# A change to a kernel

A Trainium2 kernel in raw Bass. Each change is traced through the code before it is run; then its result is given, and at the end why.

## The inputs

From the reference program:

~~~python
D_MODEL = 1024
BATCH = 1
SEQ = 2048
DEPTH = 1
EPS = 1e-6
GLA_HEADS = 4
GLA_DK = 48
GLA_DV = 96
GLA_QK_WIDTH = GLA_HEADS * GLA_DK
GLA_WIDTH = GLA_HEADS * GLA_DV
GLA_RANK = 16
GLA_GATE_NORM = 16.0
GLA_CHUNK = 64
FOX_HEADS = 6
FOX_DH = 64
FOX_WIDTH = FOX_HEADS * FOX_DH
FOX_BLOCK = 128
MEM_LEN = 256
MEM_HEADS = 4
MEM_DH = 64
MEM_WIDTH = MEM_HEADS * MEM_DH
MIX_WIDTH = GLA_WIDTH + FOX_WIDTH + MEM_WIDTH
IN_SPLITS = (GLA_QK_WIDTH, GLA_QK_WIDTH, GLA_WIDTH, GLA_RANK, GLA_WIDTH,
             FOX_WIDTH, FOX_WIDTH, FOX_WIDTH, FOX_HEADS, FOX_WIDTH,
             MEM_WIDTH, MEM_WIDTH)
IN_COLS = sum(IN_SPLITS)
kernel_name = "hymba_gla_fox_memory_block"
_drawn_inputs = setup_inputs
def setup_inputs(seed: int = 0) -> dict:
    key = jax.random.key(seed)
    ks = jax.random.split(key, 14)
    f32 = jnp.float32
    nrm = lambda k, s: jax.random.normal(k, s, f32)
    return {
        "x": nrm(ks[0], (BATCH, SEQ, D_MODEL)),
        "mem": nrm(ks[1], (BATCH, MEM_LEN, D_MODEL)),
        "norm_g": 1.0 + 0.02 * nrm(ks[2], (DEPTH, D_MODEL)),
        "w_in": nrm(ks[3], (DEPTH, D_MODEL, IN_COLS)) * D_MODEL ** -0.5,
        "w_alpha_up": nrm(ks[4], (DEPTH, GLA_RANK, GLA_QK_WIDTH)) * GLA_RANK ** -0.5,
        "b_alpha": 0.1 * nrm(ks[5], (DEPTH, GLA_QK_WIDTH)),
        "b_forget": 2.0 + 0.5 * nrm(ks[6], (DEPTH, FOX_HEADS)),
        "gla_norm_g": 1.0 + 0.02 * nrm(ks[7], (DEPTH, GLA_DV)),
        "mem_norm_g": 1.0 + 0.02 * nrm(ks[8], (DEPTH, D_MODEL)),
        "w_mem_kv": nrm(ks[9], (DEPTH, D_MODEL, 2 * MEM_WIDTH)) * D_MODEL ** -0.5,
        "w_out": nrm(ks[10], (DEPTH, MIX_WIDTH, D_MODEL)) * MIX_WIDTH ** -0.5,
        "final_norm_g": 1.0 + 0.02 * nrm(ks[11], (D_MODEL,)),
    }
def setup_inputs(seed=0):
    import zlib
    import numpy as np
    out = dict(_drawn_inputs(seed))
    spreads = {}
    factors = {'norm_g': 3.728,
     'b_alpha': 3.483,
     'gla_norm_g': 8.0,
     'mem_norm_g': 8.0,
     'final_norm_g': 2.829}
    for name, (base, spread) in spreads.items():
        noise = np.random.default_rng([zlib.crc32(name.encode()), seed]).standard_normal(out[name].shape)
        drawn = base * np.exp(spread * noise) if base else spread * noise
        out[name] = __import__('jax').numpy.asarray(drawn.astype(out[name].dtype))
    for name, factor in factors.items():
        out[name] = (out[name] * factor).astype(out[name].dtype)
    return out
~~~

## The kernel

This version passes the check below. Parts that the changes do not touch are left out, as marked.

~~~python
import concourse.bass as bass
from concourse import mybir
from contextlib import ExitStack
F32 = mybir.dt.float32
F32R = mybir.dt.float32r
BF16 = mybir.dt.bfloat16
ALU = mybir.AluOpType
ACT = mybir.ActivationFunctionType
AX = mybir.AxisListType
P = 128
D = 1024
T = 2048
M = 256
KT = D // P
TT = T // P
EPS = 1e-6
CH = 512
NCH = T // CH
GLA_H, GLA_DK, GLA_DV, GLA_R, GLA_C, GLA_GATE = 4, 48, 96, 16, 64, 16.0
FOX_H, DH = 6, 64
MEM_H = 4
# ... lines 22 to 29 left out
HI, LO = 0, 1
PASSES = [(HI, HI), (HI, LO), (LO, HI)]
class Scratch:
    def __init__(self, nc):
        def dram(name, shape, dt):
            return nc.dram_tensor(name, shape, dt).ap()
        self.split = dram("scr_split", [NSPLIT, 2, P, T], F32)
        self.gates = dram("scr_gates", [NGATE, P, T], F32)
        self.raw = dram("scr_raw", [NRAW * P, T], F32)
        self.fox_v = dram("scr_fox_v", [FOX_H, P, TT, 2 * DH], F32)
        self.mem_k = dram("scr_mem_k", [2, 2, P, M], F32)
        self.mem_v = dram("scr_mem_v", [MEM_H, P, 2, 2 * DH], F32)
        self.lr = dram("scr_lr", [GLA_R, T], F32)
        self.gla_b = dram("scr_gla_b", [64 + GLA_DK, 2, T], F32)
# ... lines 44 to 52 stand in the diff
        self.nc.clear_and_free_semaphores(self.cleared)
        self.nc.all_engine_barrier()
    def sb(self, name, shape, dt=F32, side="left"):
        return self.ctx.enter_context(self.nc.sbuf_tensor(f"{self.tag}_{name}", shape, dt, side=side))
    def ps(self, name, shape, dt=F32):
        return self.ctx.enter_context(self.nc.psum_tensor(f"{self.tag}_{name}", shape, dt))
    def sem(self, name):
        if self.cleared is None:
            return self.ctx.enter_context(self.nc.semaphore(f"{self.tag}_{name}"))
        sem = self.nc.alloc_semaphore(f"{self.tag}_{name}")
        self.cleared.append(sem)
        return sem
class Constants:
    MADE = 9
    def __init__(self, nc, ctx):
        k = Pools(nc, ctx, "all")
        self.ident = k.sb("ident", [P, P])
        self.ident_b = k.sb("ident_b", [P, P], BF16)
        self.fox_mask = k.sb("fox_mask", [P, P], BF16)
        self.gla_mask = k.sb("gla_mask", [P, 4, P])
        self.made = k.sem("made")
# ... lines 74 to 90 left out
def memory_keys_values(nc, scr, consts, tokens, mem, mem_norm_g, w_mem_kv):
    ident = consts.ident
    MT = M // P
    KV = 2 * MEM_H * DH
    QUARTERS = 4
# ... lines 96 to 115 stand in the diff
            t, c = divmod(i, 2)
            return slice(4 * c, 4 * c + 4), slice(t * P, (t + 1) * P)
        with nc.Block() as block:
            @block.sync
            def _(sp):
                for t in range(MT):
                    sp.dma_start(x[:, t, :], mem[0, t * P:(t + 1) * P, :]).then_inc(x_loaded[t], 16)
# ... lines 123 to 126 left out
                                 ).then_inc(w_loaded[n], 16)
                tokens.first_loads(sp)
                sp.wait_ge(ev_lo, 1)
# ... lines 130 to 140 stand in the diff
                    act.wait_ge(x_loaded[t], 16)
                    if t:
                        act.wait_ge(squared, t)
                    nc.scalar.activation(sq[:, :], x[:, t, :], ACT.Square,
                                         accum_out=ss[:, t:t + 1]).then_inc(squared, 1)
                def weights_high(q):
                    act.wait_ge(w_loaded[2 * q // QUARTERS], 16)
                    ks = slice(QK * q, QK * (q + 1))
                    nc.scalar.activation(wp[HI][:, ks, :], w[:, ks, :], ACT.Copy).then_inc(w_hi, 1)
                for i in range(2 * MT):
# ... lines 151 to 155 left out
                    nc.scalar.activation(xT[HI][:, ks, cols], tps[i % 2][:, :, :], ACT.Copy).then_inc(hi_done, 1)
                tokens.squares(act, 0, 0)
                act.wait_ge(k_done, MT)
# ... lines 159 to 168 stand in the diff
                nc.vector.tensor_scalar(ms[:, :], ss[:, :], 1.0 / D, EPS, ALU.mult, ALU.add).then_inc(mean_done, 1)
                dve.wait_ge(g_loaded, 16)
                dve.wait_ge(rstd_done, 1)
                for t in range(MT):
                    dve.wait_ge(x_loaded[t], 16)
                    nc.vector.scalar_tensor_tensor(xn[:, t, :], x[:, t, :], rstd[:, t:t + 1], g[:, :],
                                                   ALU.mult, ALU.mult).then_inc(normed, 1)
                def weights_low(q):
                    dve.wait_ge(w_hi, q + 1)
                    ks = slice(QK * q, QK * (q + 1))
                    nc.vector.tensor_tensor(wp[LO][:, ks, :], w[:, ks, :], wp[HI][:, ks, :].bitcast(F32),
                                            ALU.subtract).then_inc(w_lo, 1)
                for i in range(2 * MT):
# ... lines 182 to 184 left out
                    dve.wait_ge(hi_done, i + 1)
                    ks, cols = columns(i)
                    nc.vector.tensor_tensor(xT[LO][:, ks, cols], tps[i % 2][:, :, :], xT[HI][:, ks, cols].bitcast(F32),
                                            ALU.subtract).then_inc(lo_done, 1)
                tokens.normalise(dve, 0, 0)
                dve.wait_ge(ev_hi, 1)
                nc.vector.tensor_tensor(kst[LO][:, :, :], kps[:, :, :], kst[HI][:, :, :].bitcast(F32),
# ... lines 192 to 201 stand in the diff
                pool.memset(half[:, :], -0.5).then_inc(filled, 1)
                pool.memset(tokens.half[:, :], -0.5).then_inc(filled, 1)
                pool.wait_ge(filled, 2)
                pool.wait_ge(mean_done, 1)
                nc.gpsimd.tensor_tensor(rstd[:, :], ms[:, :], half[:, :], ALU.pow).then_inc(rstd_done, 1)
                for kk in range(KT):
                    tokens.split_weights(pool, kk)
                    if kk == KT // 2 - 1:
                        tokens.rstds(pool, 0, 0)
                    if kk == KT - 2:
                        tokens.rstds(pool, 0, 1)
            @block.tensor
            def _(pe):
                pe.wait_ge(consts.made, consts.MADE)
                for i in range(2 * MT):
                    t, c = divmod(i, 2)
                    pe.wait_ge(normed, t + 1)
                    if i >= 2:
                        pe.wait_ge(lo_done, i - 1)
                    for j in range(4):
                        kk = 4 * c + j
                        mm = nc.tensor.transpose(tps[c][:, j, :], xn[:, t, kk * P:(kk + 1) * P], ident[:, :])
                    mm.then_inc(transposed, 1)
                pe.wait_ge(lo_done, 2 * MT)
                for i in range(MT):
                    for kk in range(KT):
                        pe.wait_ge(w_lo, kk // QK + 1)
                        for n, (a, b) in enumerate(PASSES):
                            mm = nc.tensor.matmul(kps[:, i, :], wp[a][:, kk, i * P:(i + 1) * P], xT[b][:, kk, :],
                                                  start=(kk == 0 and n == 0), stop=(kk == KT - 1 and n == 2))
                    mm.then_inc(k_done, 1)
                tokens.transposes(pe, 0, 0, first=True)
                for t in range(MT):
                    for kk in range(KT):
                        for n, (a, b) in enumerate(PASSES):
# ... lines 237 to 243 stand in the diff
        self.nc, self.scr, self.ident, self.norm_g, self.w_tok = nc, scr, ident, norm_g, w_tok
        self.x_t = x[0].rearrange("(t p) d -> t p d", p=P)
        k, r = Pools(nc, ctx, "tok"), Pools(nc, ctx_steps, "tok")
        self.g = r.sb("g", [P, D], side="right")
        self.xin = opening.raw_weights
        self.xn = r.sb("xn", [P, D], side="right")
        self.ssq, self.mean, self.rstd, self.half = (r.sb(n, [P, 1], side="right") for n in ("ssq", "mean", "rstd", "half"))
# ... lines 251 to 265 stand in the diff
            if t == 0:
                sp.dma_start(self.g[:, :], self.norm_g[0].partition_broadcast(P)).then_inc(self.g_loaded, 16)
        for kk in range(KT):
            if kk >= self.RAW:
                sp.wait_ge(self.w_lo, kk - self.RAW + 1)
            sp.dma_start(self.w_raw[kk % self.RAW][:, :], self.w_tok[:, kk, :]
                         ).then_inc(self.w_loaded[kk % self.RAW], 16)
    def split_weights(self, pool, kk):
        raw, hi = self.w_raw[kk % self.RAW], self.w[HI][:, kk, :]
        pool.wait_ge(self.w_loaded[kk % self.RAW], 16 * (kk // self.RAW + 1))
        pool.tensor_scalar(hi, raw[:, :], 1.0, 1.0, ALU.mult, ALU.mult).then_inc(self.w_hi, 1)
        pool.wait_ge(self.w_hi, kk + 1)
        pool.tensor_tensor(self.w[LO][:, kk, :], raw[:, :], hi.bitcast(F32), ALU.subtract).then_inc(self.w_lo, 1)
# ... lines 279 to 284 left out
    def rstds(self, pool, h, s):
        t = 2 * h + s
        pool.wait_ge(self.mean_done, t + 1)
        pool.wait_ge(self.normed, t)
        pool.tensor_tensor(self.rstd[:, :], self.mean[:, :], self.half[:, :], ALU.pow).then_inc(self.rstd_done, 1)
    def normalise(self, dve, h, s):
        t = 2 * h + s
        dve.wait_ge(self.squared, t + 1)
        dve.tensor_scalar(self.mean[:, :], self.ssq[:, :], 1.0 / D, EPS, ALU.mult, ALU.add).then_inc(self.mean_done, 1)
# ... lines 294 to 296 left out
        dve.scalar_tensor_tensor(self.xn[:, :], self.xin[s][:, :], self.rstd[:, :], self.g[:, :],
                                 ALU.mult, ALU.mult).then_inc(self.normed, 1)
    def transposes(self, pe, h, s, first=False):
        t = 2 * h + s
        pe.wait_ge(self.normed, t + 1)
        for c in range(2):
            if not first:
                pe.wait_ge(self.lo_done, 2 * t - 1 + c)
# ... lines 305 to 308 left out
    def high_part(self, act, h, s):
        t = 2 * h + s
        for c in range(2):
            act.wait_ge(self.transposed, 2 * t + c + 1)
            act.activation(self.slot[s][HI][:, 4 * c:4 * c + 4, :], self.tps[c][:, :, :], ACT.Copy
                           ).then_inc(self.hi_done, 1)
    def low_part(self, dve, h, s):
        t = 2 * h + s
        for c in range(2):
            dve.wait_ge(self.hi_done, 2 * t + c + 1)
            dve.tensor_tensor(self.slot[s][LO][:, 4 * c:4 * c + 4, :], self.tps[c][:, :, :],
                              self.slot[s][HI][:, 4 * c:4 * c + 4, :].bitcast(F32), ALU.subtract
                              ).then_inc(self.lo_done, 1)
def project_tokens(nc, scr, tk, hT, fglr, w_cols):
    V = FOX_H * DH
# ... lines 324 to 335 stand in the diff
            with eng.Fori(1, TT // 2 - 1) as h:
                for s in range(2):
                    step(h, s, True, True)
            step(TT // 2 - 1, 0, True, False)
            step(TT // 2 - 1, 1, False, False)
        with nc.Block() as block:
            @block.sync
            def _(sp):
                def store(t, s):
                    sp.wait_ge(v_lo, t + 1)
                    sp.dma_start(scr.fox_v[:, :, bass.ds(t, 1), :].rearrange("h p a c -> p h (a c)"),
                                 vst[s][:, :, :, :].rearrange("p h a c -> p h (a c)").bitcast(F32)).then_inc(v_stored[s], 16)
                def step(h, s, _, more):
                    t = 2 * h + s
                    if more:
# ... lines 351 to 367 stand in the diff
                    t = 2 * h + s
                    act.wait_ge(tk.hi_done, 2 * t + 2)
# ... lines 370 to 375 stand in the diff
                    if one_more:
                        act.wait_ge(multiplied, t)
                        act.wait_ge(kept_hi, t)
                        act.wait_ge(kept_lo, t)
                        tk.high_part(nc.scalar, h + s, 1 - s)
                    if two_more:
                        tk.squares(nc.scalar, h + 1, s)
# ... lines 383 to 389 stand in the diff
            @block.vector
            def _(dve):
                def step(h, s, one_more, two_more):
                    t = 2 * h + s
                    if one_more:
                        tk.low_part(nc.vector, h + s, 1 - s)
                    if two_more:
                        tk.normalise(nc.vector, h + 1, s)
                    dve.wait_ge(v_hi, t + 1)
                    nc.vector.tensor_copy(fglr[:, bass.ds(t, 1), :].rearrange("p a c -> p (a c)"),
# ... lines 400 to 405 stand in the diff
                def keep_low(h, s):
                    t = 2 * h + s
                    pool.wait_ge(tk.lo_done, 2 * t + 2)
                    pool.sem_inc(pool_goes, 1)
                    nc.gpsimd.tensor_copy(hT[LO][:, :, bass.ds(t * P, P)], slot[s][LO][:, :, :].bitcast(F32)
                                          ).then_inc(kept_lo, 1)
                keep_low(0, 0)
                def step(h, s, one_more, two_more):
                    if two_more:
                        tk.rstds(nc.gpsimd, h + 1, s)
                    if one_more:
# ... lines 417 to 422 stand in the diff
                    t = 2 * h + s
                    if one_more:
                        tk.transposes(nc.tensor, h + s, 1 - s)
                    pe.wait_ge(tk.lo_done, 2 * t + 2)
                    if isinstance(h, int) and h == 0:
                        pe.wait_ge(tk.w_lo, KT)
                    else:
                        pe.wait_ge(v_lo, t - 1)
                    for kk in range(KT):
                        for n, (a, b) in enumerate(PASSES):
                            mm = nc.tensor.matmul(mps[s][:, 0:TOK_C], slot[s][a][:, kk, :], w[b][:, kk, :],
# ... lines 434 to 439 stand in the diff
    UNITS = NCOL * NCH
    G0 = 34
    STEPS = T // P
    M0 = 71
    TURNS = MEM_H * NCH
# ... lines 445 to 448 left out
    def sends(cls, u):
        return 2 if cls.KINDS[u // NCH] == "split" else 1
# ... lines 451 to 461 left out
def columns_and_linear_attention(nc, scr, ident, gla_mask, opening, tk, hT, fglr, w_cols, b_forget, w_alpha_up, b_alpha,
# ... lines 463 to 473 left out
    Z_UNITS = {10 + 2 * g: g for g in range(NCH)}
    LR_UNIT, CLEAR_UNIT = 7, 24
    gs = 1.0 / GLA_GATE
    QT, MB = CH // P, M // P
    MSCALE = DH ** -0.5
    turns = [(2 * r + e, g) for r in range(MEM_H // 2) for g in range(NCH) for e in range(2)]
# ... lines 480 to 486 stand in the diff
        bup = [k.sb(f"bup{p}", [KR, 1]) for p in range(PAIRS)]
        gn = k.sb("gn", [P, 3])
# ... lines 489 to 495 stand in the diff
            rT, a_full = kr.sb("rT", [FGLR, T]), kr.sb("a", [FOX_H, T])
            parts = [kr.sb(f"part{i}", [FOX_H, T], F32R) for i in (HI, LO)]
            rps = kr.ps("rps", [P, T])
        f, a = rT[0:FOX_H, :], a_full[:, :]
        decay_ctx = ExitStack()
        with decay_ctx:
            kz = Pools(nc, decay_ctx, "decay")
# ... lines 503 to 505 left out
        with gla_ctx:
            kg = Pools(nc, gla_ctx, "gla")
# ... lines 508 to 517 left out
            kps, aps, ops, ots = (kg.ps(n, [P, CH]) for n in ("kps", "aps", "ops", "ots"))
            kvps = [kg.ps(f"kvps{e}", [P, CH]) for e in range(2)]
        mka, mkb, mv = ([k.sb(f"m{n}{h}", sh, F32R) for h in range(MEM_H)] for n, sh in (
            ("ka", [P, M]), ("kb", [P, M]), ("v", [P, M // P, 2 * DH])))
        mq = [k.sb(f"mq{s}", [P, CH], F32R) for s in range(2)]
        prob = [k.sb(f"prob{s}", [P, QT, M]) for s in range(2)]
        mgate, low, o = k.sb("mgate", [P, CH]), k.sb("low", [P, CH]), k.sb("o", [P, CH])
        pT = [[k.sb(f"pT{j}{i}", [P, CH], F32R) for i in (HI, LO)] for j in range(MB)]
        om = k.sb("om", [P, CH])
# ... lines 527 to 535 stand in the diff
            k.sem, ("pads w_loaded gn_loaded lr_loaded kept z_done z_abs z_min z_exp z_ln la_done b_done "
                    "b_stored cleared").split())
        (in_loaded0, in_loaded1, v_loaded0, v_loaded1, gate_loaded0, gate_loaded1, tail_done, ep_done, em_done, ee_done, vT_done, v_copied,
         qd_done, qpad_done, k_decayed, prep_done, kT_done, attn_done, kv_done, o_done, oT_done, k_copied, masked,
         state_done, squared, ms_done, rstd_done, on_done, gate_ready, mixed, mix_stored0,
         mix_stored1) = map(
            k.sem, ("in_loaded0 in_loaded1 v_loaded0 v_loaded1 gate_loaded0 gate_loaded1 tail_done ep_done em_done ee_done vT_done v_copied "
                    "qd_done qpad_done k_decayed prep_done kT_done attn_done kv_done o_done oT_done k_copied masked "
                    "state_done squared ms_done rstd_done on_done gate_ready mixed mix_stored0 "
                    "mix_stored1").split())
        (kv_loaded0, kv_loaded1, mq_loaded0, mq_loaded1, m_filled, m_scored, m_reduced, m_maxed, m_expd, m_inverted,
         m_normed, m_transposed, m_pt_hi, m_pt_lo, m_weighed, m_low, m_added, m_gate_loaded, m_gated) = map(
            k.sem, ("kv_loaded0 kv_loaded1 mq_loaded0 mq_loaded1 m_filled m_scored m_reduced m_maxed m_expd m_inverted "
# ... lines 549 to 553 left out
        cols_loaded, stored, m_stored = tk.cols_loaded, opening.stored, opening.memory_stored
# ... lines 555 to 559 left out
        with nc.Block() as block:
            @block.sync
            def _(sp):
                def load_inputs(n):
# ... lines 564 to 567 left out
                    else:
                        sp.wait_ge(cleared, CLEARS)
                        sp.wait_ge(b_stored, 16 * NCH)
                        for parity in range(2):
                            sp.wait_ge(stored[parity], CU.sent_before(4 * 6 + parity))
# ... lines 573 to 583 left out
                def load_gate(n):
                    if n >= 2:
                        sp.wait_ge(mixed, n - 1)
                    if n % NCH == 0:
                        last = NCH * (NRAW + 2) + n // NCH
                        sp.wait_ge(stored[last % 2], CU.sent_before(last + 2))
# ... lines 590 to 640 left out
                def open_first_head(n):
                    def send(dst, src):
                        sp.dma_start(dst.bitcast(F32), src).then_inc(opening.loaded, 16)
                    def split(tile, part):
                        return scr.split[tile, part, half(0), 0:CH]
# ... lines 646 to 729 left out
            def _(pe):
# ... lines 731 to 839 left out
                mm.then_inc(rows_t, 1)
                for u in range(CU.UNITS):
# ... lines 842 to 865 left out
                        memory_scores(t)
                    if c == 0:
# ... lines 868 to 876 stand in the diff
            @block.scalar
            def _(act):
# ... lines 879 to 898 left out
                def copy_values(n):
# ... lines 900 to 902 left out
                    nc.scalar.activation(vt[:, :], ots[:, 0:GV], ACT.Copy).then_inc(v_copied, 1)
                def copy_keys(n):
# ... lines 905 to 907 left out
                    nc.scalar.activation(kt[:, :], kps[:, 0:PAIRS * KR], ACT.Copy).then_inc(k_copied, 1)
# ... lines 909 to 917 left out
                def evacuate(u):
                    j, c = divmod(u, NCH)
                    s = u % 2
# ... lines 921 to 933 stand in the diff
                    if t >= 2:
                        act.wait_ge(m_added, t - 1)
                    nc.scalar.activation(low[half(e), :], mops[t % 2][half(1 - e), :], ACT.Copy).then_inc(m_low, 1)
                def memory_high(t):
                    for j in range(MB):
# ... lines 939 to 941 left out
                        nc.scalar.activation(pT[j][HI][:, :], mtps[j][:, :], ACT.Copy).then_inc(m_pt_hi, 1)
# ... lines 943 to 955 left out
                act.wait_ge(rows_t, 1)
                nc.scalar.activation(rT[:, :], rps[0:FGLR, :], ACT.Copy).then_inc(rows_copied, 1)
                act.wait_ge(dve_rows, 1)
                nc.scalar.activation(a, f, ACT.Abs).then_inc(act_rows, 1)
                act.wait_ge(act_rows, 1)
                nc.scalar.activation(a, a, ACT.Exp, scale=-1.0).then_inc(act_rows, 1)
                act.wait_ge(act_rows, 2)
                nc.scalar.activation(a, a, ACT.Ln, bias=1.0).then_inc(act_rows, 1)
# ... lines 964 to 987 left out
            def _(dve):
# ... lines 989 to 1017 left out
                def decayed_queries(n):
# ... lines 1019 to 1021 left out
                    nc.vector.scalar_tensor_tensor(qd[n % 2][:, :, :], q[n % 2][:, :, :], GLA_DK ** -0.5, ep[:, :, :],
                                                   ALU.mult, ALU.mult).then_inc(qd_done, 1)
# ... lines 1024 to 1026 left out
                    else:
                        dve.wait_ge(cleared, CLEARS)
# ... lines 1029 to 1031 left out
                def mask(n):
# ... lines 1033 to 1035 left out
                    nc.vector.tensor_tensor(am[:, :], aps[:, :], gla_mask[:, :, :].rearrange("p h t -> p (h t)"),
                                            ALU.mult).then_inc(masked, 1)
                def normalise(n):
                    dve.wait_ge(squared, GLA_H * (n + 1))
                    nc.vector.tensor_scalar(ms[:, :], ss[:, :], 1.0 / GLA_DV, EPS, ALU.mult, ALU.add).then_inc(ms_done, 1)
# ... lines 1041 to 1045 left out
                def advance_states(n):
# ... lines 1047 to 1050 left out
                    for e in range(2):
                        m = 2 * n + e
                        for p in range(PAIRS):
                            if m:
                                dve.wait_ge(state_done, 2 * PAIRS * (m - 1) + 2 * p + 2)
                            for h in range(2):
                                rows = slice(HB * h, HB * h + GLA_DK)
                                cols = slice(h * GLA_DV, (h + 1) * GLA_DV)
                                nc.vector.scalar_tensor_tensor(
# ... lines 1060 to 1062 left out
                                    ALU.mult, ALU.add).then_inc(state_done, 1)
                def gated(n):
# ... lines 1065 to 1068 left out
                    nc.vector.tensor_tensor(mx[n % 2][:, :, :], ots[:, 0:3 * P].rearrange("p (j t) -> p j t", t=P),
                                            gate[n % 2][:, :, :], ALU.mult).then_inc(mixed, 1)
                def evacuate(u):
                    j, c = divmod(u, NCH)
                    s = u % 2
                    if CU.KINDS[j] == "split":
# ... lines 1075 to 1087 stand in the diff
                    if t >= 2:
                        dve.wait_ge(m_gated, t // 2)
                    nc.vector.tensor_tensor(o[half(e), :], mops[t % 2][half(e), :], low[half(e), :], ALU.add
                                            ).then_inc(m_added, 1)
                def memory_low_part(t, j):
                    dve.wait_ge(m_pt_hi, MB * t + j + 1)
                    nc.vector.tensor_tensor(pT[j][LO][:, :], mtps[j][:, :], pT[j][HI][:, :].bitcast(F32), ALU.subtract
                                            ).then_inc(m_pt_lo, 1)
                def memory_maxima(t, n):
                    dve.wait_ge(m_scored, 2 * t + n + 1)
                    tiles = slice(2 * n, 2 * n + 2)
                    nc.vector.tensor_reduce(mx2[:, tiles], sps[n][:, :].rearrange("p (i c) -> p i c", c=M), AX.X, ALU.max
# ... lines 1100 to 1108 left out
                def forget_sums():
                    dve.wait_ge(act_rows, 3)
                    nc.vector.scalar_tensor_tensor(f, f, 0.0, a, ALU.min, ALU.subtract).then_inc(dve_rows, 1)
# ... lines 1112 to 1115 left out
                dve.wait_ge(rows_copied, 1)
                dve.wait_ge(bias_loaded, 16)
# ... lines 1118 to 1152 left out
            def _(pool):
                def split(j):
                    s = j % 2
                    pool.wait_ge(cols_loaded[s], 16 * (j // 2 + 1))
                    if j >= 2:
                        pool.wait_ge(projected, NCH * (j - 1))
                    nc.gpsimd.tensor_scalar(w[s][HI][:, :, :], w_raw[s][:, :, :], 1.0, 1.0, ALU.mult, ALU.mult
                                            ).then_inc(w_hi, 1)
                    pool.wait_ge(w_hi, j + 1)
                    nc.gpsimd.tensor_tensor(w[s][LO][:, :, :], w_raw[s][:, :, :], w[s][HI][:, :, :].bitcast(F32),
                                            ALU.subtract).then_inc(w_lo, 1)
# ... lines 1164 to 1189 left out
                def clear_tiles():
# ... lines 1191 to 1195 left out
                    for r in range(RING):
                        for p in range(PAIRS):
                            pool.memset(S[r][p][:, :], 0.0).then_inc(cleared, 1)
# ... lines 1199 to 1203 left out
                def gates(n):
# ... lines 1205 to 1207 left out
                    for j in range(3):
                        nc.gpsimd.tensor_scalar(gate[n % 2][:, j, :], gate[n % 2][:, j, :], gn[:, j:j + 1], 1.0,
                                                ALU.mult, ALU.mult).then_inc(gate_ready, 1)
                def decayed_keys(n):
# ... lines 1212 to 1215 left out
                    nc.gpsimd.tensor_tensor(kd[:, :, :], kk_[n % 2][:, :, :], em[:, :, :], ALU.mult).then_inc(k_decayed, 1)
                    pool.wait_ge(ee_done, n + 1)
                    nc.gpsimd.tensor_tensor(kte[:, :, :], kk_[n % 2][:, :, :], ee[:, :, :], ALU.mult).then_inc(k_decayed, 1)
# ... lines 1219 to 1225 left out
                def fill_opening():
                    pool.wait_ge(w_lo, NCOL)
# ... lines 1228 to 1232 left out
                    pool.memset(kb[DH:DH + 4, :].bitcast(F32), 1.0).then_inc(opening.filled, 1)
                    pool.wait_ge(opening.filled, 2)
                def clear_keys():
# ... lines 1236 to 1238 left out
                    for h in range(MEM_H):
                        pool.memset(mkb[h][half(1), :].bitcast(F32), 0.0).then_inc(m_filled, 1)
                    pool.wait_ge(m_filled, MEM_H)
                def memory_norm(t):
                    pool.wait_ge(m_inverted, t + 1)
                    for i in range(QT):
                        nc.gpsimd.tensor_scalar(prob[t % 2][:, i, :], prob[t % 2][:, i, :], rinv[t % 2][:, i:i + 1], 1.0,
                                                ALU.mult, ALU.mult).then_inc(m_normed, 1)
                def memory_output(n):
                    pool.wait_ge(m_gate_loaded, 16 * (n + 1))
                    pool.wait_ge(m_added, 2 * (n + 1))
# ... lines 1250 to 1256 stand in the diff
                    pool.memset(wup[p][:, :], 0.0).then_inc(pads, 1)
                    pool.memset(bup[p][:, :], 0.0).then_inc(pads, 1)
                pool.memset(minus_half[:, :], -0.5)
                forget_rows()
                reset_marks()
                for u in range(CU.UNITS):
                    j, c = divmod(u, NCH)
                    if c == 0 and j >= 1 and j + 1 < NCOL:
                        split(j + 1)
# ... lines 1266 to 1287 left out
class Ring:
    def __init__(self, it, per):
        self.it, self.per = it, per
    def at(self, n):
        return self.it * self.per + n
class Opening:
    TILES = ("qa", "qb", "ka", "kb", "v")
    LOADS = 9
    def __init__(self, nc, ctx):
        k = Pools(nc, ctx, "open")
        base = nc.sbuf_base
        self.tile = k.sb("tile", [P, len(self.TILES), CH], F32R)
        self.zeroed, self.filled, self.loaded = k.sem("zeroed"), k.sem("filled"), k.sem("loaded")
        self.raw_weights = [nc.alloc_sbuf_tensor_at(f"open_raw{s}", [P, D], F32, offset=base + 4 * D * s) for s in range(2)]
        self.stored, self.memory_stored = [k.sem(f"stored{s}") for s in range(2)], k.sem("memory_stored")
    def part(self, name):
        return self.tile[:, self.TILES.index(name), :]
    def values(self):
        return self.part("v").rearrange("p (b c) -> p b c", c=2 * DH)
class Head:
    def __init__(self, nc, ctx, scr, e, opening=None):
        self.scr, self.e, self.opening = scr, e, opening
        k = Pools(nc, ctx, f"fox{e}")
        self.n0 = 0 if opening is None else 1
        self.base = nc.sbuf_base
        self.tiles = {n: k.sb(n, [P, T - CH * self.n0], F32R) for n in ("qa", "qb", "ka", "kb")}
        self.v = k.sb("v", [P, TT - 4 * self.n0, 2 * DH], F32R)
        self.zeroed, self.filled = k.sem("zeroed"), k.sem("filled")
        self.loaded = [k.sem("loaded")] if opening is None else (
            [opening.loaded] + [k.sem(f"loaded{g}") for g in range(1, NCH)])
# ... lines 1318 to 1321 left out
    def values(self, c0, n=1):
# ... lines 1323 to 1328 left out
        zeroed, filled, before = self.zeroed, self.filled, c0 - self.n0
# ... lines 1330 to 1364 left out
def forgetting_attention(nc, scr, ident, ident_b, mask, opening, first, weights_out):
# ... lines 1366 to 1380 left out
    ctx = ExitStack()
    with ctx:
# ... lines 1383 to 1398 left out
        tps = [k.ps(f"tps{b}", [P, CH]) for b in range(3)]
# ... lines 1400 to 1406 left out
        gate_loaded, stored = (gate_loaded0, gate_loaded1), weights_out.heads_stored
# ... lines 1408 to 1429 left out
        with nc.Block() as block:
# ... lines 1431 to 1657 left out
            def _(pool):
# ... lines 1659 to 1665 left out
                def round_(r, last):
                    G = Ring(r, n_turns)
                    def diagonals(t):
                        parts, sums = rparts[t % 2], rinv[t % 2]
# ... lines 1670 to 1705 left out
class OutWeights:
    OWN = 3
    ORDER = [4 * g + a for g in reversed(range(NCH)) for a in range(TT // NCH)]
    def __init__(self, nc, ctx, scr, w_out, final_norm_g):
        self.nc, self.scr, self.w_out, self.final_norm_g = nc, scr, w_out, final_norm_g
        k = Pools(nc, ctx, "outw")
        self.g = k.sb("g", [P, D])
        self.raw = [k.sb(f"raw{s}", [P, D]) for s in range(self.OWN)]
        self.mix_raw = [k.sb(f"mix{s}", [P, MIX_T, P]) for s in range(2)]
        self.loaded, self.g_loaded = [k.sem(f"loaded{kk}") for kk in range(MIX_T)], k.sem("g_loaded")
        self.mix_loaded = [k.sem(f"mix_loaded{s}") for s in range(2)]
        self.heads_stored = [k.sem(f"heads_stored{s}") for s in range(2)]
# ... lines 1718 to 1725 left out
        for kk in range(self.OWN):
# ... lines 1727 to 1729 left out
def project_out(nc, out, x, weights, head_stores):
# ... lines 1731 to 1733 left out
    ORDER, w_raw, mix_raw, g = weights.ORDER, weights.raw, weights.mix_raw, weights.g
    LAST = TT - 1
    ctx = ExitStack()
    with ctx:
# ... lines 1738 to 1740 left out
        xin, y, o = ([k.sb(f"{n}{s}", [P, D]) for s in range(2)] for n in ("x", "y", "o"))
# ... lines 1742 to 1749 left out
        x_loaded, stored = (x_loaded0, x_loaded1), (stored0, stored1)
        def parts(n):
# ... lines 1752 to 1855 left out
def hymba_block(nc, out, x, mem, norm_g, w_cols, w_tok, w_alpha_up, b_alpha, b_forget, gla_norm_g, mem_norm_g,
                w_mem_kv, w_out, final_norm_g):
    scr = Scratch(nc)
    ctx = ExitStack()
    with ctx:
# ... lines 1861 to 1864 left out
        with h_ctx:
            steps_ctx = ExitStack()
            with steps_ctx:
                tokens = TokenStage(nc, h_ctx, steps_ctx, scr, ident, x, norm_g, w_tok, opening)
                memory_keys_values(nc, scr, consts, tokens, mem, mem_norm_g, w_mem_kv)
                kh = Pools(nc, h_ctx, "h")
                hT = [kh.sb(f"T{i}", [P, KT, T], F32R) for i in (HI, LO)]
# ... lines 1872 to 1908 left out
~~~

## The check

Each version is built for the chip and then run in the instruction-level simulator with its race detector on. The run must end, and the outputs must be finite and agree with the reference within bounds. A version can fail by a data race, a semaphore race, a deadlock, NaN or inf, wrong values, a read of memory that it has not written, or a refusal by the build. The simulator fills memory that was never written with NaN and refuses most reads of bytes that still belong to an earlier tile. The race detector takes semaphore waits and drains, with what follows from them, as order. Queue order serves between TensorE's matmuls and transposes, except in the row-tile case below; on another engine it does not order a compute instruction's write after an earlier compute instruction's read, whatever the distance. It also counts as data races, when nothing orders them, two engines on one PSUM bank and 32-partition quadrant, reads included; two matmuls from different row tiles of one tiling mode into one bank and quadrant; and two Pool instructions in which different Q7 cores both read or both write the same 16 partitions, the cores being counted from each operand's start partition. A wait on an engine's compute instruction covers its earlier compute instructions. Most reads of SBUF or PSUM bytes last written under another tensor's name are refused, padding included.

## Change 1, to the kernel above

~~~diff
--- before.py
+++ after.py
@@ -44,9 +44,9 @@
         self.crow = dram("scr_crow", [4, FOX_H, T], F32)
         self.mix = dram("scr_mix", [TT, P, MIX_T, P], F32)
 class Pools:
-    def __init__(self, nc, ctx, tag, clears=False):
+    def __init__(self, nc, ctx, tag, clears=False, cleared=None):
         self.nc, self.ctx, self.tag = nc, ctx, tag
-        self.cleared = [] if clears else None
+        self.cleared = [] if clears else cleared
         if clears:
             ctx.callback(self.clear)
     def clear(self):
@@ -96,20 +96,19 @@
     QK = KT // QUARTERS
     ctx = ExitStack()
     with ctx:
-        k = Pools(nc, ctx, "mem", clears=True)
+        k = Pools(nc, ctx, "mem", cleared=tokens.cleared)
         x, g, xn, sq = k.sb("x", [P, MT, D]), k.sb("g", [P, D]), k.sb("xn", [P, MT, D]), k.sb("sq", [P, D])
         xT = [k.sb(f"xT{i}", [P, KT, M], F32R) for i in (HI, LO)]
         w = k.sb("w", [P, KT, KV])
         wp = [k.sb(f"w{i}", [P, KT, KV], F32R) for i in (HI, LO)]
         kst = [k.sb(f"k{i}", [P, MT, M], F32R) for i in (HI, LO)]
-        vst = k.sb("v", [P, MT, MEM_H, 2, DH], F32R)
         ss, ms, rstd, half = (k.sb(n, [P, MT]) for n in ("ss", "ms", "rstd", "half"))
         tps = [k.ps(f"tps{i}", [P, 4, P]) for i in range(2)]
-        kps, vps = k.ps("kps", [P, MT, M]), k.ps("vps", [P, MT, M])
+        kps, vps = k.ps("kps", [P, MT, M]), tokens.vps
         x_loaded0, x_loaded1, g_loaded, w_loaded0, w_loaded1, filled, squared, mean_done, rstd_done, normed = map(
             k.sem, "x_loaded0 x_loaded1 g_loaded w_loaded0 w_loaded1 filled squared mean_done rstd_done normed".split())
-        transposed, hi_done, lo_done, w_hi, w_lo, k_done, v_done, ev_hi, ev_lo, stored = map(
-            k.sem, "transposed hi_done lo_done w_hi w_lo k_done v_done ev_hi ev_lo stored".split())
+        transposed, hi_done, lo_done, w_hi, w_lo, k_done, ev_hi, ev_lo, stored = map(
+            k.sem, "transposed hi_done lo_done w_hi w_lo k_done ev_hi ev_lo stored".split())
         x_loaded, w_loaded = (x_loaded0, x_loaded1), (w_loaded0, w_loaded1)
         half_k = KT // 2
         def columns(i):
@@ -130,11 +129,7 @@
                 for i in range(MT):
                     for part in (HI, LO):
                         sp.dma_start(scr.mem_k[i, part], kst[part][:, i, :].bitcast(F32)).then_inc(stored, 16)
-                for t in range(MT):
-                    sp.wait_ge(ev_lo, t + 2)
-                    sp.dma_start(scr.mem_v[:, :, t, :].rearrange("h p c -> p h c"),
-                                 vst[:, t, :, :, :].rearrange("p h a c -> p h (a c)").bitcast(F32)).then_inc(stored, 16)
-                sp.wait_ge(stored, 16 * 3 * MT)
+                sp.wait_ge(stored, 16 * 2 * MT)
             @block.scalar
             def _(act):
                 for t in range(MT):
@@ -159,10 +154,6 @@
                 nc.scalar.activation(kst[HI][:, :, :], kps[:, :, :], ACT.Copy).then_inc(ev_hi, 1)
                 tokens.high_part(act, 0, 0)
                 tokens.squares(act, 0, 1)
-                act.wait_ge(v_done, MT)
-                for t in range(MT):
-                    nc.scalar.activation(vst[:, t, :, HI, :], vps[:, t, :].rearrange("p (h c) -> p h c", c=DH),
-                                         ACT.Copy).then_inc(ev_hi, 1)
             @block.vector
             def _(dve):
                 dve.wait_ge(squared, MT)
@@ -192,10 +183,6 @@
                                         ALU.subtract).then_inc(ev_lo, 1)
                 tokens.low_part(dve, 0, 0)
                 tokens.normalise(dve, 0, 1)
-                dve.wait_ge(ev_hi, 1 + MT)
-                for t in range(MT):
-                    nc.vector.tensor_tensor(vst[:, t, :, LO, :], vps[:, t, :].rearrange("p (h c) -> p h c", c=DH),
-                                            vst[:, t, :, HI, :].bitcast(F32), ALU.subtract).then_inc(ev_lo, 1)
             @block.gpsimd
             def _(pool):
                 consts.make(pool)
@@ -237,7 +224,7 @@
                             mm = nc.tensor.matmul(vps[:, t, :], xT[a][:, kk, t * P:(t + 1) * P],
                                                   wp[b][:, kk, M:2 * M],
                                                   start=(kk == 0 and n == 0), stop=(kk == KT - 1 and n == 2))
-                    mm.then_inc(v_done, 1)
+                    mm.then_inc(tokens.memory_values, 1)
 class TokenStage:
     RAW = 4
     def __init__(self, nc, ctx, ctx_steps, scr, ident, x, norm_g, w_tok, opening):
@@ -251,15 +238,24 @@
         self.w_raw = [r.sb(f"wraw{s}", [P, TOK_C], side="right") for s in range(self.RAW)]
         self.w = [r.sb(f"w{i}", [P, KT, TOK_C], F32R, side="right") for i in (HI, LO)]
         self.slot = [[k.sb(f"slot{s}{i}", [P, KT, P], F32R) for i in (HI, LO)] for s in range(2)]
+        self.tps = [k.ps(f"tps{c}", [P, 4, P]) for c in range(2)]
         self.cols_loaded = [k.sem(f"cols_loaded{s}") for s in range(2)]
+        self.v_stored = [k.sem(f"v_stored{s}") for s in range(2)]
+        self.w_col_hi, self.w_col_lo, self.projected = k.sem("w_col_hi"), k.sem("w_col_lo"), k.sem("projected")
         k = Pools(nc, ctx_steps, "tok", clears=True)
-        self.tps = [k.ps(f"tps{c}", [P, 4, P]) for c in range(2)]
+        self.cleared = k.cleared
+        self.vps = k.ps("vps", [P, M // P, M])
+        self.memory_values, self.memory_hi, self.memory_lo = k.sem("memory_values"), k.sem("memory_hi"), k.sem("memory_lo")
         self.junk = k.ps("junk", [P, 2 * CH])
         (self.g_loaded, self.w_hi, self.w_lo, self.squared, self.mean_done, self.rstd_done, self.normed,
          self.transposed, self.hi_done, self.lo_done) = map(
             k.sem, "g_loaded w_hi w_lo squared mean_done rstd_done normed transposed hi_done lo_done".split())
         self.x_loaded = [k.sem(f"x_loaded{s}") for s in range(2)]
         self.w_loaded = [k.sem(f"w_loaded{s}") for s in range(self.RAW)]
+    def raw_column(self, s):
+        return self.xin[s][:, :].rearrange("p (k c) -> p k c", c=P)
+    def column_bank(self, s):
+        return self.tps[s][:, :, :].rearrange("p a c -> p (a c)")
     def first_loads(self, sp):
         for t in range(2):
             sp.dma_start(self.xin[t][:, :], self.x_t[t]).then_inc(self.x_loaded[t], 16)
@@ -324,12 +320,14 @@
     slot, w = tk.slot, tk.w
     ctx = ExitStack()
     with ctx:
-        k = Pools(nc, ctx, "tok2", clears=True)
+        k = Pools(nc, ctx, "tok2", cleared=tk.cleared)
         vst = [k.sb(f"vst{s}", [P, FOX_H, 2, DH], F32R) for s in range(2)]
         mps = [k.ps(f"mps{s}", [P, CH]) for s in range(2)]
-        (kept_hi, kept_lo, multiplied, v_hi, v_lo, v_stored0, v_stored1, pool_goes, act_goes) = map(
-            k.sem, "kept_hi kept_lo multiplied v_hi v_lo v_stored0 v_stored1 pool_goes act_goes".split())
-        v_stored = (v_stored0, v_stored1)
+        (kept_hi, kept_lo, multiplied, v_hi, v_lo, pool_goes, act_goes) = map(
+            k.sem, "kept_hi kept_lo multiplied v_hi v_lo pool_goes act_goes".split())
+        v_stored, MT = tk.v_stored, M // P
+        def memory_values(t):
+            return tk.vps[:, t, :].rearrange("p (h c) -> p h c", c=DH), vst[t][:, 0:MEM_H, :, :]
         def steps(eng, step):
             for t in (0, 1):
                 step(0, t, True, True)
@@ -351,17 +349,19 @@
                         sp.wait_ge(tk.normed, t + 1)
                         sp.dma_start(tk.xin[s][:, :], tk.x_t[bass.ds(t + 2, 1)].rearrange("a p d -> (a p) d")
                                      ).then_inc(tk.x_loaded[s], 16)
+                    if isinstance(h, int) and h == 0:
+                        sp.wait_ge(tk.memory_lo, s + 1)
+                        sp.dma_start(scr.mem_v[:, :, s, :].rearrange("h p c -> p h c"),
+                                     vst[s][:, 0:MEM_H, :, :].rearrange("p h a c -> p h (a c)").bitcast(F32)
+                                     ).then_inc(v_stored[s], 16)
+                    if isinstance(h, int) and h == TT // 2 - 1:
+                        sp.wait_ge(tk.normed, t + 1)
+                        sp.dma_start(tk.xin[s][:, :], w_cols[s].rearrange("p k c -> p (k c)")
+                                     ).then_inc(tk.cols_loaded[s], 16)
                     if not (isinstance(h, int) and t == 0):
                         store(t - 1, 1 - s)
                 steps(sp, step)
-                for s in range(2):
-                    if s:
-                        sp.wait_ge(tk.normed, TT)
-                    sp.dma_start(tk.xin[s][:, :], w_cols[s].rearrange("p k c -> p (k c)")
-                                 ).then_inc(tk.cols_loaded[s], 16)
                 store(TT - 1, 1)
-                for s in range(2):
-                    sp.wait_ge(v_stored[s], 16 * TT // 2)
             @block.scalar
             def _(act):
                 def keep_high(h, s):
@@ -370,6 +370,10 @@
                     act.sem_inc(act_goes, 1)
                     nc.scalar.activation(hT[HI][:, :, bass.ds(t * P, P)], slot[s][HI][:, :, :].bitcast(F32), ACT.Copy
                                          ).then_inc(kept_hi, 1)
+                for t in range(MT):
+                    values, parts = memory_values(t)
+                    act.wait_ge(tk.memory_values, t + 1)
+                    nc.scalar.activation(parts[:, :, HI, :], values, ACT.Copy).then_inc(tk.memory_hi, 1)
                 keep_high(0, 0)
                 def step(h, s, one_more, two_more):
                     t = 2 * h + s
@@ -383,7 +387,7 @@
                     if one_more:
                         keep_high(h + s, 1 - s)
                     act.wait_ge(multiplied, t + 1)
-                    act.wait_ge(v_stored[s], 16 * h)
+                    act.wait_ge(v_stored[s], 16 * (h + 1))
                     nc.scalar.activation(vst[s][:, :, HI, :], mps[s][:, 0:V].rearrange("p (h c) -> p h c", c=DH),
                                          ACT.Copy).then_inc(v_hi, 1)
                 steps(act, step)
@@ -400,6 +404,11 @@
                                           mps[s][:, V:TOK_C])
                     nc.vector.tensor_tensor(vst[s][:, :, LO, :], mps[s][:, 0:V].rearrange("p (h c) -> p h c", c=DH),
                                             vst[s][:, :, HI, :].bitcast(F32), ALU.subtract).then_inc(v_lo, 1)
+                for t in range(MT):
+                    values, parts = memory_values(t)
+                    dve.wait_ge(tk.memory_hi, MT)
+                    nc.vector.tensor_tensor(parts[:, :, LO, :], values, parts[:, :, HI, :].bitcast(F32), ALU.subtract
+                                            ).then_inc(tk.memory_lo, 1)
                 steps(dve, step)
             @block.gpsimd
             def _(pool):
@@ -417,6 +426,14 @@
                         keep_low(h + s, 1 - s)
                 steps(pool, step)
                 pool.wait_ge(kept_lo, TT)
+                pool.wait_ge(kept_hi, TT - 1)
+                pool.wait_ge(multiplied, TT - 1)
+                pool.wait_ge(tk.cols_loaded[0], 16)
+                nc.gpsimd.tensor_scalar(slot[0][HI][:, :, :], tk.raw_column(0), 1.0, 1.0, ALU.mult, ALU.mult
+                                        ).then_inc(tk.w_col_hi, 1)
+                pool.wait_ge(tk.w_col_hi, 1)
+                nc.gpsimd.tensor_tensor(slot[0][LO][:, :, :], tk.raw_column(0), slot[0][HI][:, :, :].bitcast(F32),
+                                        ALU.subtract).then_inc(tk.w_col_lo, 1)
             @block.tensor
             def _(pe):
                 def step(h, s, one_more, _):
@@ -434,6 +451,14 @@
                                                   start=(kk == 0 and n == 0), stop=(kk == KT - 1 and n == 2))
                     mm.then_inc(multiplied, 1)
                 steps(pe, step)
+                pe.wait_ge(kept_hi, NCH)
+                pe.wait_ge(kept_lo, NCH)
+                pe.wait_ge(tk.w_col_lo, 1)
+                for kk in range(KT):
+                    for n, (a, b) in enumerate(PASSES):
+                        mm = nc.tensor.matmul(tk.column_bank(0), slot[0][a][:, kk, :], hT[b][:, kk, 0:CH],
+                                              start=(kk == 0 and n == 0), stop=(kk == KT - 1 and n == 2))
+                mm.then_inc(tk.projected, 1)
 class ColumnUnits:
     KINDS = ["raw"] * NRAW + ["gate"] * NGATE + ["split"] * NSPLIT
     FIRST_SPLIT = NRAW + NGATE
@@ -480,7 +505,7 @@
     ctx = ExitStack()
     with ctx:
         k = Pools(nc, ctx, "cg")
-        w_raw = [tile[:, :].rearrange("p (k c) -> p k c", c=P) for tile in tk.xin]
+        w_raw = [tk.raw_column(s) for s in range(2)]
         w = tk.slot
         stage = [[k.sb(f"stage{s}{i}", [P, CH]) for i in (HI, LO)] for s in range(2)]
         wup = [k.sb(f"wup{p}", [GLA_R, KR]) for p in range(PAIRS)]
@@ -489,7 +514,7 @@
         bf = k.sb("bf", [FOX_H, 1])
         dec = [k.sb(f"dec{s}", [KR, PAIRS, P // GLA_C]) for s in range(2)]
         ss, ms, rstd, minus_half = (k.sb(n, [P, GLA_H]) for n in ("ss", "ms", "rstd", "minus_half"))
-        cps = [k.ps(f"cps{s}", [P, CH]) for s in range(2)]
+        cps = [tk.column_bank(s) for s in range(2)]
         rows_ctx = ExitStack()
         with rows_ctx:
             kr = Pools(nc, rows_ctx, "rows")
@@ -527,9 +552,10 @@
         mx2 = k.sb("mx2", [P, QT])
         nm, rsum, rinv = ([k.sb(f"{n}{s}", [P, QT]) for s in range(2)] for n in ("nm", "rsum", "rinv"))
         sps, mtps, mops = ([k.ps(f"{n}{s}", [P, CH]) for s in range(2)] for n in ("sps", "mtps", "mops"))
-        (w_hi, w_lo, projected, hi_done, evacuated, bias_loaded, rows_t, rows_copied, act_rows,
+        w_hi, w_lo, projected, v_stored = tk.w_col_hi, tk.w_col_lo, tk.projected, tk.v_stored
+        (hi_done, evacuated, bias_loaded, rows_t, rows_copied, act_rows,
          dve_rows, pool_rows, rows_stored) = map(
-            k.sem, ("w_hi w_lo projected hi_done evacuated bias_loaded rows_t rows_copied act_rows "
+            k.sem, ("hi_done evacuated bias_loaded rows_t rows_copied act_rows "
                     "dve_rows pool_rows rows_stored").split())
         (pads, w_loaded, gn_loaded, lr_loaded, kept, z_done, z_abs, z_min, z_exp, z_ln, la_done, b_done,
          b_stored, cleared) = map(
@@ -868,9 +894,11 @@
                         pe.wait_ge(w_lo, j + 1)
                     if u >= 2:
                         pe.wait_ge(evacuated, u - 1)
+                    if u == 0:
+                        continue
                     for kk in range(KT):
                         for r, (a_, b_) in enumerate(PASSES):
-                            mm = nc.tensor.matmul(cps[u % 2][:, :], w[j % 2][a_][:, kk, :],
+                            mm = nc.tensor.matmul(cps[u % 2], w[j % 2][a_][:, kk, :],
                                                   hT[b_][:, kk, c * CH:(c + 1) * CH],
                                                   start=(kk == 0 and r == 0), stop=(kk == KT - 1 and r == 2))
                     mm.then_inc(projected, 1)
@@ -921,13 +949,13 @@
                     if CU.KINDS[j] == "split":
                         act.wait_ge(projected, u + 1)
                         act.wait_ge(stored[s], CU.sent_before(u))
-                        nc.scalar.activation(stage[s][HI][:, :].bitcast(F32R), cps[s][:, :], ACT.Copy).then_inc(hi_done, 1)
+                        nc.scalar.activation(stage[s][HI][:, :].bitcast(F32R), cps[s], ACT.Copy).then_inc(hi_done, 1)
                     elif CU.KINDS[j] == "gate":
                         act.wait_ge(projected, u + 1)
                         act.wait_ge(stored[s], CU.sent_before(u))
                         if c == 0:
                             act.wait_ge(evacuated, u)
-                        nc.scalar.activation(stage[s][HI][:, :], cps[s][:, :], ACT.Silu).then_inc(evacuated, 1)
+                        nc.scalar.activation(stage[s][HI][:, :], cps[s], ACT.Silu).then_inc(evacuated, 1)
                 def memory_low(t):
                     e = turns[t][0] % 2
                     act.wait_ge(m_weighed, t + 1)
@@ -1075,13 +1103,16 @@
                         dve.wait_ge(hi_done, u - NCH * CU.FIRST_SPLIT + 1)
                         if c == 0:
                             dve.wait_ge(evacuated, u)
-                        nc.vector.tensor_tensor(stage[s][LO][:, :].bitcast(F32R), cps[s][:, :], stage[s][HI][:, :],
+                        nc.vector.tensor_tensor(stage[s][LO][:, :].bitcast(F32R), cps[s], stage[s][HI][:, :],
                                                 ALU.subtract).then_inc(evacuated, 1)
                     elif CU.KINDS[j] == "raw":
                         dve.wait_ge(projected, u + 1)
                         if u >= 2:
                             dve.wait_ge(stored[s], CU.sent_before(u))
-                        nc.vector.tensor_copy(stage[s][HI][:, :], cps[s][:, :]).then_inc(evacuated, 1)
+                        else:
+                            for i in range(2):
+                                dve.wait_ge(v_stored[i], 16 * (TT // 2 + 1))
+                        nc.vector.tensor_copy(stage[s][HI][:, :], cps[s]).then_inc(evacuated, 1)
                 def memory_add(t):
                     e = turns[t][0] % 2
                     dve.wait_ge(m_low, t + 1)
@@ -1250,7 +1281,6 @@
                     if n:
                         pool.wait_ge(m_stored, 16 * n)
                     nc.gpsimd.tensor_tensor(om[:, :], o[:, :], mgate[:, :], ALU.mult).then_inc(m_gated, 1)
-                split(0)
                 pool.dma_start(bf[:, :], b_forget.rearrange("a h -> h a")).then_inc(bias_loaded, 16)
                 split(1)
                 for p in range(PAIRS):
~~~

### Trace

1. Hunks in order.
- `Pools` takes a `cleared` list.
- The memory stage uses `tokens.cleared`, drops `vst`, `v_done`, its two value DMAs and the ACT and DVE value blocks; `stored` ends at `16 * 2 * MT`; the PE increments `tokens.memory_values`.
- `TokenStage`: `tps`, `v_stored`, `w_col_hi`, `w_col_lo`, `projected` move to the long-lived pool; `vps` and three `memory_*` semaphores join the step pool; two view helpers.
- `project_tokens`: shared clear list, memory values through `vst[s][:, 0:MEM_H]`, column loads inside `step`, final `v_stored` waits removed, Pool splits column 0, PE computes unit 0.
- Column stage: `w_raw`, `cps` and four semaphores come from `tk`; `u == 0` skips; DVE waits on `v_stored` for u < 2; `split(0)` goes.

2. Clear list. `self.cleared = [] if clears else cleared` hands over the same list object, and `sem` appends to it. The callback was registered in `steps_ctx` by `clears=True`, so memory and tok2 semaphores are cleared once, after both blocks. Memory keeps about 19 semaphores alive through tok2, beside 26 of tok and 7 of tok2: below the 256 on the core, of which some are reserved. Names differ by tag, and `w_col_hi` avoids tok's `w_hi`.

3. PSUM. `vps` is 2·256·4 = 2048 B, one bank. Memory stage: tok `tps` 2, `vps` 1, `junk` 2, memory `tps` 2, `kps` 1 = 8. Token stage: 2 + 1 + 2 + 2 (`mps`) = 7. Column stage: the two retained `tps` banks replace the two `cps` banks, so its sum is unchanged. It fits.

4. Memory counts. `stored` receives 2·MT = 4 DMAs, 64, and the wait is `16 * 2 * MT` = 64. `ev_hi` is needed only to 1, `ev_lo` only to 1. The PE's `mm.then_inc(tokens.memory_values, 1)` is per t, final value 2.

5. Does freeing the memory tiles race with the last value matmuls? They read `xT` and `wp`, and `hT` is then placed there. ACT waits `memory_values` for 1 and 2 before `keep_high(0, 0)`. Pool's `keep_low(0, 0)` waits only `tk.lo_done` 2, which predates those matmuls. The memory pool's own barrier is gone, so Pool depends on the Block exit. The clear callback runs `clear_and_free_semaphores` with no printed barrier before it, which needs the Block exit to join the engines. Whether that join drains the PE is not printed. The all-engine barrier is described as drain plus wait across five engines, and such a join closes this. Some risk remains.

6. Memory values. ACT reads `vps` for t = 0, 1 and writes `vst[0]`, `vst[1]` HI, reaching `memory_hi` 2. DVE waits `memory_hi, MT` even for t = 0, so ACT and DVE never meet in the one `vps` bank; the Trainium skill's PSUM page counts even two reads there as a collision. PE finished through `memory_values`. Operands are one PSUM input and one SBUF input, legal. Both value groups share a bank, but the t = 0 group is complete before t = 1 starts, and `start` clears bits, not data.

7. `vst` ring. SP at step(0,s) waits `memory_lo` s+1 and stores four heads into `mem_v`. ACT at t = 0 waits `v_stored[0]` 16, which is that DMA. At t = 6, h = 3: memory plus t = 0, 2, 4 give 64 = 16·4. At t = 15, h = 7: memory plus t = 1..13 odd give 8·16 = 128, matching. Each subsequent store on one semaphore waits `v_lo`, whose chain includes the preceding full count, so increments of two DMAs never mix. DVE writes LO only after `v_hi`, hence after the same wait.

8. Column loads. At step(7,0) SP waits `normed` 15, then overwrites `xin[0]`; ACT's squares and DVE's normalise of t = 14 are both behind that count. At step(7,1) it waits `normed` 16 for `xin[1]`. Could SP block `store(13)` that ACT needs? `normed` 15 comes from the h = 6 iteration's two-ahead work and does not depend on store 13. No cycle.

9. Pool's column split into `slot[0]`. Last even token is t = 14. `multiplied` 15 covers PE's reads, `kept_hi` 15 ACT's, `kept_lo` 16 Pool's own, and `keep_low` for t = 14 already waited `lo_done` 30, covering DVE's read of HI. `cols_loaded[0]` 16 covers the data. The LO subtraction waits `w_col_hi` 1, so the Pool read-after-write is ordered. Sizes: `xin` 1024 = 8·128, matching `slot`.

10. PE's unit 0. It reads `hT` columns 0:512, tokens 0 to 3; `kept_hi` 4 and `kept_lo` 4 cover them. `w_col_lo` 1 covers both weight parts. `column_bank(0)` is `tps[0]`, last used for c = 0 of t = 15, whose ACT and DVE reads are covered by PE's `lo_done` 32. Pool's wait for the column split depends on nothing PE does afterwards: no deadlock.

11. Column-stage counts. `projected` carries 1; u = 0 skips only the matmuls and increment, which are the last lines of its iteration. u = 1 writes `cps[1]` and makes 2. u = 2 waits `evacuated` 1 before bank 0 is rewritten. `split(1)` waits `w_hi` 2, correct after the inherited 1; `split(2)` waits `projected` 4 before rewriting `slot[0]`.

12. Removed final `v_stored` waits. DMAs may still read the freed `vst`, 2·3072 = 6144 B. The next left allocation printed is `stage`, 4·2048 = 8192 B, which covers it if the base is equal. First writes there are DVE's u = 0 and u = 1, after both semaphores reach 16·9 = 144: one memory DMA and eight stores each. Later ACT gate writes wait `evacuated`, behind DVE. Names: each stage tile is written before it is sent.

13. Those DMAs also write `fox_v` and `mem_v` in DRAM. Readers include `open_first_head` and the memory loads, whose waits are left out. Any that follows an SP wait on an evacuated unit inherits DVE's 144. The `stored` waits printed in `load_inputs` are of this kind, but the placement of the value loads cannot be checked.

14. Weighing. No printed line gives a fault. The riskiest new access is the early overwrite of `vst`'s bytes by `stage`, closed by `dve.wait_ge(v_stored[i], 16 * (TT // 2 + 1))`. Remaining exposure is a data race, at the memory Block exit (step 5) or on the DRAM values (step 13). The forecast is a pass.

Verdict before the run: it passes the check (chance of passing: 80 in 100).

### Result

The version passed the check.

## Why change 1 passed

A near version failed with a data race:

~~~text
PsumBankConflict: PSUM bank conflict (core 0): DVE READ(tok_vps) and the earlier Activation READ(tok_vps) both use PSUM bank 2, partitions 0-31, and nothing orders them: the earlier instruction is Activation instruction #17 and engine DVE is only synchronized with Activation instructions through #16.
Prior Instruction I-454 : ACT Activation wait:S[tok_memory_values]>=2 out=[dt.float32r@tok2_vst1_set:[[768, 128], [128, 4], [1, 64]]] in=[dt.float32@tok_vps_set+256:[[512, 128], [1, 256]], 0, 1, 0] func=ActivationFunctionType.Copy  update:S[tok_memory_hi]++1
[cut]
~~~

From that version to this one:

~~~diff
--- before.py
+++ after.py
@@ -407,5 +407,5 @@
                 for t in range(MT):
                     values, parts = memory_values(t)
-                    dve.wait_ge(tk.memory_hi, t + 1)
+                    dve.wait_ge(tk.memory_hi, MT)
                     nc.vector.tensor_tensor(parts[:, :, LO, :], values, parts[:, :, HI, :].bitcast(F32), ALU.subtract
                                             ).then_inc(tk.memory_lo, 1)
~~~

The tightest place is the single bank of `tk.vps`, `[P, M // P, M]` in F32: 2 · 256 · 4 = 2048 B per partition. Both value groups lie in it. In `project_tokens` ACT reads both groups into the HI parts, and DVE reads them again to form LO.

DVE runs `dve.wait_ge(tk.memory_hi, MT)` before each subtraction, with MT = 2. ACT's reads for t = 0 and t = 1 are then both complete before DVE touches the bank.

The near version waited `t + 1`. DVE's t = 0 read could start at `memory_hi` 1, while ACT instruction I-454, waiting on `tok_memory_values` at 2 and reading from offset 256, was still unordered with it. The message names that: `DVE READ(tok_vps)` against `Activation READ(tok_vps)`, bank 2, partitions 0-31, DVE synchronised only through ACT #16 and not #17.

The deciding rule is that two engines may not access one bank and quadrant unordered, disjoint columns and reads included. The check and the Trainium skill's PSUM page both state it, and the message applies it. The page measured ScalarE-read with VectorE-read collisions on trn2, with the error raised and mostly wrong data. This kernel's failing version on a chip: not run.

The trace in hindsight. The forecast was right. Step 6 decided it: it named the one-bank hazard, including reads against reads, and quoted the wait for `MT`.

One reason in step 6 is false: `memory_values` does not show the PE finished for ACT's first read. That read waits for 1, which covers only the t = 0 group, while the t = 1 matmuls write the same bank. Only the exit of the memory Block, which is not printed, can order them before it.

Recounting agrees: 8 and 7 PSUM banks, 16·(3+1) = 64 at t = 6, 128 at t = 15, and 16·9 = 144 before `stage` is written.

Step 14 ranked the reuse of `vst` bytes as riskiest, but the near run shows the bank wait of step 6 was the failure demonstrated. Steps 5 and 13 rested on the unprinted Block exit and DRAM readers' waits; step 12 rested on an assumed equal base. The pass settles all three for the simulator only.

To carry over. When two engines' reads of a shared PSUM tile are moved or split per slice, count whether the slices share a bank. If they do, and share a quadrant, each read of the one engine there must be ordered against each read of the other: here the second engine waits for all of the first engine's reads, not only for the matching slice.
